# A change to a kernel

A Trainium2 kernel in raw Bass. Each change is traced through the code before it is run; then its result is given, and at the end why.

## The inputs

From the reference program:

~~~python
D_MODEL = 1024
BATCH = 1
SEQ = 512
DEPTH = 2
N_META = 16
D_MIX = D_MODEL
D_CONV = D_MIX // 2
CONV_WIDTH = 31
N_HEADS = 8
HEAD_DIM = 64
D_ATTN = N_HEADS * HEAD_DIM
N_IDX_HEADS = 8
IDX_DIM = 64
TOPK_MAX = 256
ROPE_THETA = 10000.0
Q_BLOCK = 64
POS_BLOCK = 128
LN_EPS = 1e-5
IDX_SCALE = IDX_DIM ** -0.5
IDX_W_SCALE = N_IDX_HEADS ** -0.5
DEEPNORM_ALPHA = (2.0 * DEPTH) ** 0.25
DEEPNORM_BETA = (8.0 * DEPTH) ** -0.25
IN_SIZES = [D_CONV, D_CONV, D_CONV, D_ATTN, D_ATTN, D_ATTN, D_ATTN,
            N_IDX_HEADS * IDX_DIM, IDX_DIM, N_IDX_HEADS]
D_IN = sum(IN_SIZES)
IN_SPLITS = [sum(IN_SIZES[:i + 1]) for i in range(len(IN_SIZES) - 1)]
DEPTH_2 = 1
GRID_W = 64
N_Q_HEADS = 8
N_KV_HEADS = 2
GQA_GROUP = N_Q_HEADS // N_KV_HEADS
ATTN_WIDTH = N_Q_HEADS * HEAD_DIM
KV_WIDTH = N_KV_HEADS * HEAD_DIM
Q_BLOCK_2 = 128
AXIAL_DIM = HEAD_DIM // 2
CHUNK = 128
N_GROUPS = 8
GMLP_WIDTH = 512
GROUP_DIM = GMLP_WIDTH // N_GROUPS
N_BRANCHES = 2
EPS = 1e-6
def setup_inputs(seed=0):
    out = dict(first_inputs(seed))
    for name, value in second_inputs(seed + 1).items():
        if name != "x":
            out[name + "_2"] = value
    return out
def setup_inputs(seed=0):
    import zlib
    import numpy as np
    out = dict(_drawn_inputs(seed))
    spreads = {}
    factors = {'conv_b': 8.0,
     'conv_ln_g': 8.0,
     'conv_ln_b': 8.0,
     'post_ln_g': 3.804,
     'post_ln_b': 3.414,
     'q_gain_2': 22.035,
     'k_gain_2': 8.0,
     'ln_v_gain_2': 23.06,
     'ln_v_bias_2': 57.509,
     'b_spatial_2': 22.08,
     'b_merge_2': 8.0}
    for name, (base, spread) in spreads.items():
        noise = np.random.default_rng([zlib.crc32(name.encode()), seed]).standard_normal(out[name].shape)
        drawn = base * np.exp(spread * noise) if base else spread * noise
        out[name] = __import__('jax').numpy.asarray(drawn.astype(out[name].dtype))
    for name, factor in factors.items():
        out[name] = (out[name] * factor).astype(out[name].dtype)
    return out
~~~

## The kernel

This version passes the check below. Parts that the changes do not touch are left out, as marked.

~~~python
from contextlib import ExitStack
import numpy as np
import concourse.bass as bass
from concourse import mybir
ALU = mybir.AluOpType
ACT = mybir.ActivationFunctionType
F32 = mybir.dt.float32
F32R = mybir.dt.float32r
BF16 = mybir.dt.bfloat16
P = 128
D = 1024
KD = D // P
SEQ = 512
META = 16
L = META + SEQ
# ... lines 16 to 18 left out
CT = DC // P
# ... lines 20 to 22 left out
DEPTH = 2
ALPHA = (2.0 * DEPTH) ** 0.25
LN_EPS = 1e-5
EPS = 1e-6
# ... lines 27 to 36 left out
END = [s + n for s, n in zip(START, SIZE)]
# ... lines 38 to 54 left out
def weight_stream():
# ... lines 56 to 65 left out
    def output(l, tiles):
        for n in range(2):
            for half in range(2):
                blocks.append(((l, "wo", n, half), BLOCK, (l, "wo", n, tiles[-1])))
            uses.extend((l, "wo", n, t) for t in tiles)
    def early_output(l, tiles):
        blocks.append(((l, "wo", 0, 0), BLOCK, (l, "wo", 0, 4, "conv")))
        blocks.append(((l, "wo", 1, 0), BLOCK, (l, "wo", 1, 3, "conv")))
        for n in range(2):
            blocks.append(((l, "wo", n, 1), BLOCK, (l, "wo", n, 4)))
        for n in range(2):
            uses.extend((l, "wo", n, t) for t in tiles if (n, t) < (1, 3) and t < 4)
        uses.extend([(l, "wo", 0, 4, "conv"), (l, "wo", 1, 4, "conv"), (l, "wo", 1, 3, "conv"), (l, "wo", 1, 3),
                     (l, "wo", 0, 4), (l, "wo", 1, 4)])
# ... lines 80 to 90 left out
    for l in range(DEPTH):
# ... lines 92 to 99 left out
        gates(l, "zc")
# ... lines 101 to 104 left out
    halves(l, "q", range(4))
    for name in ("vin", "u", "gb"):
        halves(l, name, range(4))
    pairs(l, "ga")
    for c in range(0, 2 * KD, 2):
        blocks.append(((l, "gm", c), BLOCK, (l, "gm", c + 1)))
        uses.extend([(l, "gm", c), (l, "gm", c + 1)])
    for d in (0, 4):
        for name in ("yb", "ya"):
            blocks.append(((l, name, d), BLOCK, (l, name, d + 3)))
        uses.extend((l, name, d + i) for i in range(4) for name in ("yb", "ya"))
    output(l, range(4))
    return blocks, uses
BLOCKS, USES = weight_stream()
NUMBER = {key: n for n, (key, _, _) in enumerate(BLOCKS)}
SPLIT_AT = {}
for _n in range(RING, len(BLOCKS)):
    _at = USES.index(BLOCKS[_n - RING][2]) + 1
    if USES[_at] in SPLIT_AT and USES[_at][1] != "wo":
        _at += 1
    SPLIT_AT.setdefault(USES[_at], []).append(_n)
V_CONVW = 0
V_CONVB = V_CONVW + DEPTH * TAP_COUNT * CT
V_CLNG = V_CONVB + DEPTH * CT
V_CLNB = V_CLNG + DEPTH * CT
V_BMERGE = V_CLNB + DEPTH * CT
V_BSPAT = V_BMERGE + 2 * KD
V_COUNT = V_BSPAT + GROUPS
def attention_items(l):
    return [(t, hd) for t in query_tiles(l) for hd in range(HEADS)]
BESIDE_INDEX = (("a", 2), ("g", 2), ("a", 3), ("g", 3))
# ... lines 136 to 160 stand in the diff
    TAPS += [(0, 11 + _i), (1, _i)]
TAPS += [(1, tap) for tap in range(TAP_COUNT - 11, TAP_COUNT)]
TAPS += [(2, tap) for tap in range(15)]
for _i in range(TAP_COUNT - 15):
# ... lines 165 to 179 stand in the diff
    first = TAPS_AHEAD
    for i, count in enumerate(TAPS_BY_ITEM):
        todo["dve"][i].append(("taps", first, first + count))
        first += count
    for t, i, forth, back in CONV_AT[l]:
# ... lines 185 to 193 stand in the diff
    for j, t in enumerate(tiles[:-1]):
        i = (j + 1) * HEADS + 1
        todo["dve_middle"][i].append(("y", "attn", t))
        todo["act"][i].append(("hi", "attn", t))
        todo["pool"][i + 1].append(("lo", "attn", t))
    for i, j, key in SPLITS_AT[l]:
        todo["act"][i].append(("split", NUMBER[(l, *key)], 0))
        todo["act"][j].append(("split", NUMBER[(l, *key)], 1))
        todo["pool"][j].append(("weights", NUMBER[(l, *key)]))
    for i, part, t, buf in OUTPUT_AT[l]:
        todo["pe"][i].append(("wo", part, t, buf))
        todo["dve"][i + 1].append(("residual", part, t))
    for t, i in POST_AT[l]:
        todo["dve"][i].append(("aggregate", t))
        todo["pool"][i].append(("deviation", "post", t))
        todo["dve"][i + 1].append(("post", t))
        if l == DEPTH - 1:
            todo["act"][i + 1].append(("square", t))
# ... lines 212 to 218 stand in the diff
Y_SLOT = {"attn": 0, "conv": 1}
SHIFT_USES = [(l, name, c) for l in range(DEPTH)
              for name, c in [("g", 0), ("g", 1)] + [("qi", c) for c in range(CT)] + [("ki", 0), ("g", 2), ("g", 3)]
              + [(name, c) for name in ("q", "k") for c in range(CT)]]
SHIFT_AT = {use: n for n, use in enumerate(SHIFT_USES)}
class Signal:
    def __init__(self, sem, counted):
        self.sem = sem
        self.counted = counted
        self.steps = {}
    def mark(self, step):
        assert step not in self.steps, step
        self.steps[step] = len(self.steps) + 1
        return self.sem
    def at(self, step):
        if self.counted is None:
            return 1
        return self.counted[step]
def build(nc, io, counted):
    with ExitStack() as ctx:
        signals = {}
        known_bufs = counted["psum"] if counted else None
        psum_of = {}
        def signal(name):
            s = Signal(ctx.enter_context(nc.semaphore(name)), counted[name] if counted else None)
            signals[name] = s
            return s
        where = [1152]
        def sb(name, shape, dtype=F32, at=None):
            size = 2 if dtype == BF16 else 4
            n = size
            for s in shape[1:]:
                n *= s
            n = -(-n // 32) * 32
            offset = where[0] if at is None else at
            if at is None:
                where[0] += n
            return nc.alloc_sbuf_tensor_at(name, shape, dtype, offset=offset)
        whi = [sb(f"w_hi{i}", [P, BLOCK], F32R) for i in range(RING)]
        RAW_AT = where[0]
        raw = [sb(f"w_raw{i}", [P, BLOCK]) for i in range(RING)]
        wlo = [sb(f"w_lo{i}", [P, BLOCK], F32R, at=RAW_AT + 4 * BLOCK * i) for i in range(RING)]
        xhi = sb("x_hi", [P, KD, L], F32R)
        xlo = sb("x_lo", [P, KD, L], F32R)
        H_AT = where[0]
        h = sb("h", [P, 5, D])
        ident = sb("ident", [P, P])
        COS_AT = where[0]
        cos = sb("cos", [P, L])
        sin = sb("sin", [P, L])
        vec = sb("vec", [P, V_COUNT])
        bmerge = sb("b_merge_half", [P, 2 * KD])
        widx = sb("w_idx", [P, 4, HEADS])
        stats = sb("stats", [P, 5, 2, 6])
        meanvar = sb("meanvar", [P, 5, 2])
        veps = sb("var_eps", [P, 16])
        rstd = sb("rstd", [P, 16])
        squares = sb("qk_squares", [P, 4, 10])
        unit = sb("qk_unit", [P, 4, 10])
# ... lines 278 to 284 stand in the diff
        u = sb("u", [P, CT, 560])
        ACC_AT = where[0]
        acc = sb("conv_acc", [P, CT, L])
        ln_g = sb("post_ln_g", [P, D], at=ACC_AT)
        ln_b = sb("post_ln_b", [P, D], at=ACC_AT + 4 * D)
        assert 2 * D <= CT * L
        zc = sb("zc", [P, CT, L])
        QI_AT = where[0]
        qi = sb("q_idx", [P, CT, L])
        za = sb("za", [P, CT, L], at=QI_AT)
        Q_AT = where[0]
        q = sb("q", [P, CT, L])
        relu = [sb(f"relu{i}", [P, L], at=Q_AT + 4 * L * i) for i in range(8)]
        K_AT = where[0]
        k = sb("k", [P, CT, L])
        xt0 = sb("x_first", [P, KD, L], at=Q_AT)
        hn = [sb("h_normed0", [P, D], at=K_AT + 4 * D), sb("h_normed1", [P, D], at=where[0])]
        v = sb("v", [P, 5, DC])
        XS_AT = where[0]
        xs = [sb(f"shifted{i}", [P, L]) for i in range(4)]
        cnorm = [None] + [sb(f"conv_normed{t}", [P, DC], at=XS_AT + 2048 * (t - 1)) for t in MAIN]
        SC_AT = where[0]
        score = sb("score", [P, SCORES])
        pt = [sb("probs_t0", [P, 640], at=SC_AT), sb("probs_t1", [P, 640], at=SC_AT + 2560),
              sb("probs_t2", [P, SEQ], at=U_AT + 128), sb("probs_t3", [P, SEQ], at=U_AT + 4 * 560 + 128)]
        pt_meta = [pt[0][0:META, SEQ:SEQ + P], pt[1][0:META, SEQ:SEQ + P],
                   sb("probs_t2_meta", [P, P], at=U_AT + 8 * 560 + 128)[0:META, :],
                   sb("probs_t3_meta", [P, P], at=U_AT + 8 * 560 + 640)[0:META, :]]
        square = sb("square", [P, D], at=SC_AT)
        KI_AT = where[0]
        ki = sb("k_idx", [P, L])
        mask = sb("mask", [P, SCORES + 16], BF16)
# ... lines 317 to 325 left out
        gain = sb("norm_gain", [P, D], at=SL_AT)
        square_early = sb("square_early", [P, D], BF16, at=TH_AT)
# ... lines 328 to 370 left out
        fgain = sb("final_gain", [P, D], at=H_AT)
        bank = {x: ctx.enter_context(nc.psum_tensor(f"psum_{x}", [P, 2, 512], F32)) for x in "ABCD"}
        def psum(use):
            name, first = known_bufs[use] if known_bufs else ("A", 0)
# ... lines 375 to 389 left out
        dve_took = signal("dve_took")
# ... lines 391 to 393 left out
        exp_made = signal("exp_made")
# ... lines 395 to 413 left out
        pool_step = signal("pool_step")
        set_up = signal("set_up")
        normed = signal("normed")
        TAKEN_BY_DVE = {"za", "zc", "fwd", "S", "wo", "xT", "vmix", "gmT", "ya", "yb", "qkT"}
        def taken(use):
            if use[1] in ("O", "O2"):
                return y_made.sem, y_made.at((use[0], "attn", use[2]))
# ... lines 421 to 423 left out
        extras = {l: attention_extras(l) for l in range(DEPTH)}
# ... lines 425 to 427 left out
        def _(sp):
            def load_weights(n):
                key, width, _ = BLOCKS[n]
# ... lines 431 to 439 left out
            def load_post_ln(l):
                sp.wait_ge(psum_full.sem, psum_full.at((l, "fwd", 4)))
                sp.dma_start(ln_g[:, :], row(io["post_ln_g"][l], D)).then_inc(ln_loaded, 16)
                sp.dma_start(ln_b[:, :], row(io["post_ln_b"][l], D)).then_inc(ln_loaded, 16)
            def load_block2():
                sp.wait_ge(psum_full.sem, psum_full.at((DEPTH - 1, "fwd", 4)))
                for dst, src in (
                    (c2[:, :, :], io["axial_cos"]), (s2[:, :, :], io["axial_sin"]),
                    (qg[:, :], row(io["q_gain_2"][0], HD)), (kg[:, :], row(io["k_gain_2"][0], HD)),
                    (fgain[:, :], row(io["final_gain_2"], D)),
                ):
                    sp.dma_start(dst, src).then_inc(block2_loaded, 16)
                sp.wait_ge(y_made.sem, y_made.at((DEPTH - 1, "conv", 4)))
                sp.dma_start(gain[:, :], row(io["norm_gain_2"][0], D)).then_inc(gain_loaded, 16)
# ... lines 454 to 487 left out
        def _(act):
# ... lines 489 to 510 left out
            def shift_buffer(use):
                n = SHIFT_AT[use]
                if n >= 4:
# ... lines 514 to 516 left out
                    elif before[1] in ("q", "k"):
# ... lines 518 to 521 left out
            def take_channels(l, name, c):
                use = (l, name, c)
                first = META if l and name in ("q", "qi") else 0
                ps, _ = halves(use, first)
# ... lines 526 to 529 left out
                elif name == "g":
                    buf = shift_buffer(use)
                    act.activation(pair(buf[:, :]), ps, ACT.Tanh, scale=0.5).then_inc(act_took.mark(use), 1)
                else:
                    dst = {"qi": qi, "q": q, "k": k}[name]
                    if name == "qi" and l == 1 and c == 0:
                        act.wait_ge(y_made.sem, y_made.at((0, "attn", 4)))
# ... lines 537 to 546 left out
            def take_index_keys(l):
                use = (l, "ki", 0)
                ps, _ = halves(use, 0)
# ... lines 550 to 576 left out
            def gate_tanh(l, name, c, half):
                use = (l, name, c, half)
                a, b = column_halves(META if l else 0)[half]
                if l == 1 and name == "zc":
                    act.wait_ge(y_made.sem, y_made.at((0, "conv", 4)))
                act.activation({"za": za, "zc": zc}[name][:, c, a:b], full(use)[:, 0, 0:b - a], ACT.Tanh, scale=0.5) \
# ... lines 583 to 591 left out
            def exps(l, i):
                t, hd = items[l][i]
                n = SIZE[t]
                act.wait_ge(dve_took.sem, dve_took.at((l, "S", t, hd)))
                act.activation(e[i % 4][0:n, 0:END[t]], e[i % 4][0:n, 0:END[t]], ACT.Exp, scale=-1.0,
                               bias=nmax[0:n, i % 4:i % 4 + 1],
                               accum_out=psums[0:n, i % 4:i % 4 + 1]).then_inc(exp_made.mark((l, i)), 1)
            def take_probs_t(l, i):
# ... lines 600 to 604 left out
                if t == 0:
                    act.activation(dst[0:META, 0:n], bank["A"][0:META, 0, 0:n], ACT.Copy).then_inc(act_took.mark(use), 1)
                elif t < 4:
                    act.activation(dst[:, 0:t * P + n], bank["A"][:, 0, 0:t * P + n], ACT.Copy) \
                        .then_inc(act_took.mark(use), 1)
                else:
                    act.activation(dst[:, 0:t * P], bank["A"][:, 0, 0:t * P], ACT.Copy)
                    act.activation(pt_meta[i % 4][:, 0:n], bank["B"][0:META, 1, 0:n], ACT.Copy) \
                        .then_inc(act_took.mark(use), 1)
            def y_hi(l, part, t):
                c = 0 if part == "conv" else CT
                j = Y_SLOT[part]
                act.wait_ge(y_made.sem, y_made.at((l, part, t)))
                act.activation(xhi[:, c:c + CT, START[t]:END[t]], yt[j][:, :, 0:SIZE[t]], ACT.Copy) \
                    .then_inc(hi_made.mark((l, part, t)), 1)
            def pair_meta(step, pair_, ks, n):
                act.activation(pair_[:, ks, 0:n], xhi[:, ks, 0:n], ACT.Copy)
                act.activation(pair_[:, ks, 32:32 + n], xlo[:, ks, 0:n], ACT.Copy) \
                    .then_inc(meta_paired.mark(step), 1)
            def conv_affine(l, t):
                use = (l, "back", t)
                ps = full(use)
                if t - 2 in query_tiles(l):
                    act.wait_ge(y_made.sem, y_made.at((l, "conv", t - 2)))
                n = SIZE[t]
                for c in range(CT):
                    at = l * CT + c
                    got = act.activation(sl[t % 2][:, c, 0:n], ps[:, 0, c * P:c * P + n], ACT.Identity,
                                         scale=vec[:, V_CLNG + at:V_CLNG + at + 1], bias=vec[:, V_CLNB + at:V_CLNB + at + 1])
                got.then_inc(act_took.mark(use), 1)
                act.wait_ge(act_took.sem, act_took.at(use))
                act.activation(th[t % 2][:, :, 0:n], sl[t % 2][:, :, 0:n], ACT.Tanh, scale=0.5) \
                    .then_inc(exp_made.mark((l, "tanh", t)), 1)
            def x_hi(l, t):
                use = (l, "xT", t)
                ps = full(use)
                n = SIZE[t]
                act.activation(xhi[:, :, START[t]:END[t]],
                               ps[:, :, :].rearrange("p a (k n) -> p (a k) n", n=P)[:, :, 0:n], ACT.Copy) \
                    .then_inc(hi_made.mark((l, "x", t)), 1)
            def squares(t, dst):
                l = DEPTH - 1
# ... lines 647 to 653 stand in the diff
                act.activation(xhi[:, 2 * c:2 * c + 2, :], xt0[:, 2 * c:2 * c + 2, :], ACT.Copy) \
                    .then_inc(hi_made.mark((0, "x0", c)), 1)
                if c == 0:
                    act.wait_ge(raw_loaded[0], 16)
                    for half in range(2):
                        a, b = half * BLOCK // 2, (half + 1) * BLOCK // 2
                        act.activation(whi[0][:, a:b], raw[0][:, a:b], ACT.Copy) \
                            .then_inc(hi_made.mark((0, "w0", half)), 1)
            split_hi(1)
            act.wait_ge(consts_loaded, 64)
            act.activation(bmerge[:, :], vec[:, V_BMERGE:V_BSPAT], ACT.Copy, scale=0.5) \
                .then_inc(small_made.mark("bmerge"), 1)
            act.wait_ge(small_made.sem, small_made.at("bmerge"))
            for l in range(DEPTH):
                if l == 0:
                    for name in ("a", "g"):
                        for c in (0, 1):
                            take_channels(l, name, c)
                            if name == "a":
                                split_hi(2 + c)
                else:
                    for c in (0, 1):
                        for name in ("a", "g"):
                            take_channels(l, name, c)
                for c in range(CT):
                    take_channels(l, "qi", c)
                take_index_keys(l)
                for i, (name, c) in enumerate(BESIDE_INDEX):
                    take_channels(l, name, c)
                    if i == 0:
                        index_weights(l)
# ... lines 685 to 693 left out
                for gate in GATES_AHEAD[:2]:
                    gate_tanh(l, *gate)
                split_hi(NUMBER[(l, "zc", 0)])
                for gate in GATES_AHEAD[2:]:
                    gate_tanh(l, *gate)
                todo = extras[l]["act"]
                n = len(items[l])
                def woven(i):
                    for op in todo[i]:
                        if op[0] in ("za", "zc"):
                            gate_tanh(l, *op)
                        elif op[0] == "affine":
                            conv_affine(l, op[1])
                        elif op[0] == "split":
                            split_hi(*op[1:])
                        elif op[0] == "square":
                            squares(op[1], square_early)
                        elif op[0] == "meta":
# ... lines 712 to 714 left out
                            pair_meta((l, part), meta_pair[1], slice(0, CT) if part == "conv" else slice(CT, KD), META)
# ... lines 716 to 727 left out
                y_hi(l, "attn", 4)
                next_blocks((l, "wo", 1, 4, "conv"))
                if l < DEPTH - 1:
                    x_hi(l, 0)
                    x_hi(l, 1)
                    next_blocks((l, "wo", 1, 3))
                    for t in (2, 3, 4):
                        x_hi(l, t)
                    next_blocks((l, "wo", 1, 4))
                else:
# ... lines 738 to 740 left out
                    next_blocks((l, "wo", 1, 3))
                    x_hi(l, 3)
                    squares(4, square)
                    next_blocks((l, "wo", 1, 4))
                    x_hi(l, 4)
            def take_rows(name, t):
# ... lines 747 to 751 left out
                elif name == "kv":
                    act.activation(qrow[t][:, 8:10, :], ps[:, 0, 0:P].rearrange("p (h d) -> p h d", d=HD), ACT.Copy)
                    act.activation(v2[:, t, :], ps[:, 0, P:2 * P], ACT.Copy).then_inc(act_took.mark(use), 1)
                elif name == "vin":
                    act.activation(vv[:, t, :], ps[:, 0, :], ACT.Gelu_apprx_tanh).then_inc(act_took.mark(use), 1)
                elif name == "u":
# ... lines 758 to 785 left out
            def exps2(i):
# ... lines 787 to 789 left out
                act.activation(e2[i % 3][:, :], psum(use)[:, 0, :], ACT.Exp, bias=nmax[:, i % 4:i % 4 + 1],
                               accum_out=psums[:, i % 4:i % 4 + 1]).then_inc(act_took.mark(use), 1)
# ... lines 792 to 798 left out
            def part_hi(part, t):
# ... lines 800 to 804 left out
                else:
                    act.wait_ge(y_made.sem, y_made.at((2, "attn", t)))
                    act.activation(attn_hi[:, :, c0:c1], yt2[t % 2][:, :].rearrange("p (c n) -> p c n", n=P), ACT.Copy) \
                        .then_inc(hi_made.mark((2, "attn", t)), 1)
# ... lines 809 to 825 left out
            for i in range(0, n, 2):
# ... lines 827 to 831 left out
                if i and i % HEADS == 0:
                    part_hi("attn", i // HEADS - 1)
# ... lines 834 to 840 left out
            part_hi("attn", 3)
# ... lines 842 to 848 left out
            next_blocks((2, "wo", 0, 0))
            for t in range(4):
                act.wait_ge(dve_took.sem, dve_took.at((2, "wo", 1, t)))
                act.activation(tg[:, 2 * t:2 * t + 2, :], h[:, t + 1, :].rearrange("p (a b) -> p a b", a=2), ACT.Square,
                               accum_out=psums[:, t:t + 1]).then_inc(exp_made.mark(("out", t)), 1)
        @block.gpsimd
        def _(pool):
            def split_lo(n):
                width = BLOCKS[n][1]
                pool.wait_ge(weights_minus.sem, weights_minus.at(n))
                pool.dma_start(wlo[n % RING][:, 0:width], io["weights"][n, :, 0:width], accum_op=ALU.add) \
                    .then_inc(weights_lo[n % RING], 16)
            def next_blocks(use):
                for n in SPLIT_AT.get(use, []):
                    split_lo(n)
            def reciprocal_deviation(step, src, n, rows, slot, scale, eps):
                pool.tensor_scalar(veps[0:rows, slot:slot + n], src, scale, eps, ALU.mult, ALU.add) \
                    .then_inc(pool_step.mark(step), 1)
                pool.wait_ge(pool_step.sem, pool_step.at(step))
                pool.tensor_tensor(rstd[0:rows, slot:slot + n], veps[0:rows, slot:slot + n],
                                   minus_half[0:rows, 0:n], ALU.pow).then_inc(rstd_made.mark(step), 1)
            def part_low(l, part, t):
                n = SIZE[t]
                c = 0 if part == "conv" else CT
                pool.wait_ge(hi_made.sem, hi_made.at((l, part, t)))
                pool.tensor_tensor(xlo[:, c:c + CT, START[t]:END[t]], yt[Y_SLOT[part]][:, :, 0:n],
                                   xhi[:, c:c + CT, START[t]:END[t]].bitcast(F32), ALU.subtract) \
                    .then_inc(part_lo.mark((l, part, t)), 1)
            def rope(use):
                l, name, c = use
                first = META if l and name == "q" else 0
                buf = xs[SHIFT_AT[use] % 4][:, first:L]
                turned = {"q": q, "k": k}[name][:, c, first:L]
                pool.wait_ge(act_took.sem, act_took.at(use))
                pool.tensor_tensor(buf, buf, sin[:, first:L], ALU.mult).then_inc(pool_step.mark((use, "sin")), 1)
                pool.tensor_tensor(turned, turned, cos[:, first:L], ALU.mult).then_inc(pool_step.mark((use, "cos")), 1)
                pool.wait_ge(pool_step.sem, pool_step.at((use, "cos")))
                pool.tensor_tensor(turned, turned, buf, ALU.add).then_inc(pool_rope.mark(use), 1)
            def ln_deviation(step, t, rows):
                pool.wait_ge(stats_made.sem, stats_made.at(step))
# ... lines 889 to 895 stand in the diff
            pool.wait_ge(set_up.sem, set_up.at("mask"))
            pool.affine_select(out=mask[0:META, MASK0_AT:MASK0_AT + META],
                               in_=mask[0:META, MASK0_AT:MASK0_AT + META], compare_op=ALU.is_ge, fill=HIDE,
                               base=0, pattern=[[-1, META]], channel_multiplier=1) \
                .then_inc(set_up.mark("mask0"), 1)
            for n in range(BY_DVE, RING):
                split_lo(n)
            pool.wait_ge(consts_loaded, 64)
            for l in range(DEPTH):
                for use in USES[USES.index((l, "a", 0)):USES.index((l, "q", 0))]:
                    next_blocks(use)
                for t in INDEX_ORDER:
                    a = SCORE_AT[t] + START[t]
                    pool.wait_ge(score_added.sem, score_added.at((l, HEADS - 1, t)))
                    pool.affine_select(out=score[:, a:a + P], in_=score[:, a:a + P], compare_op=ALU.is_ge,
                                       fill=FILL, base=0, pattern=[[-1, P]], channel_multiplier=1) \
                        .then_inc(causal_done.mark((l, "score", t)), 1)
                for use in USES[USES.index((l, "q", 0)):USES.index((l, "za", 0, 0))]:
                    if use[1] in ("q", "k"):
                        rope(use)
                    next_blocks(use)
                pool.wait_ge(act_took.sem, act_took.at((l, "v", 0)))
                pool.tensor_tensor(v[0:META, 0, :], v[0:META, 0, :], e[3][0:META, 0:DC], ALU.add) \
                    .then_inc(pool_step.mark((l, "v", 0)), 1)
                for t in MAIN:
                    a = SCORE_AT[t] + START[t]
                    pool.wait_ge(mask_made.sem, mask_made.at((l, t)))
                    pool.affine_select(out=mask[:, a:a + P], in_=mask[:, a:a + P], compare_op=ALU.is_ge,
                                       fill=HIDE, base=0, pattern=[[-1, P]], channel_multiplier=1) \
                        .then_inc(causal_done.mark((l, "mask", t)), 1)
                split_lo(NUMBER[(l, "zc", 0)])
                for ops in extras[l]["pool"]:
                    for op in ops:
                        if op[0] == "deviation":
                            ln_deviation((l, *op[1:]), op[2], SIZE[op[2]])
                        elif op[0] == "weights":
                            split_lo(op[1])
                        elif op[0] == "clear":
                            pool.wait_ge(psum_full.sem, psum_full.at((l, "back", 0)))
                            pool.memset(meta_pair[1][:, :, :].bitcast(F32), 0.0).then_inc(set_up.mark("meta"), 1)
                        elif op[0] == "input":
# ... lines 937 to 939 left out
                part_low(l, "attn", 4)
                next_blocks((l, "wo", 1, 4, "conv"))
# ... lines 942 to 944 left out
                next_blocks((l, "wo", 1, 3))
# ... lines 946 to 948 left out
                next_blocks((l, "wo", 1, 4))
            def unit_scale(name, t):
# ... lines 951 to 953 left out
                pool.tensor_scalar(squares[:, t, h0:h1], squares[:, t, h0:h1], 1.0 / HD, EPS, ALU.mult, ALU.add) \
# ... lines 955 to 966 left out
            for t in range(4):
                pool.wait_ge(stats_made.sem, stats_made.at((2, "v", t)))
                reciprocal_deviation((2, "v", t), meanvar[:, t, 1:2], 1, P, 12 + t, 1.0, EPS)
# ... lines 970 to 977 left out
            next_blocks((2, "wo", 0, 0))
            for t in range(4):
                pool.wait_ge(exp_made.sem, exp_made.at(("out", t)))
                reciprocal_deviation(("out", t), psums[:, t:t + 1], 1, P, t, 1.0 / D, EPS)
        @block.tensor
        def _(pe):
# ... lines 984 to 997 left out
            def weights(n):
                if 0 < n < BY_DVE:
                    pe.wait_ge(first_lo.sem, first_lo.at(n))
                elif n:
# ... lines 1002 to 1018 left out
            def pieces_of(l, name):
                (a, m), (_, b) = column_halves(META if l and name in ("zc", "za", "q", "qi") else 0)
# ... lines 1021 to 1027 left out
            def gate_half(l, name, c, half, buf):
                use = (l, name, c, half)
                w, cols, at = channel_weights(l, name, c)
                _, a, b = pieces_of(l, name)[half]
# ... lines 1032 to 1069 left out
            def logits(uses, banks, qs, ks_of, hd, t):
# ... lines 1071 to 1075 left out
                for i, (a, b) in enumerate(pieces):
# ... lines 1077 to 1082 left out
            def index_scores(l, hd):
                pe.wait_ge(rope_made.sem, rope_made.at((l, "ki", "copy")))
                pe.wait_ge(rope_made.sem, rope_made.at((l, "qi", hd // 2)))
                for t in INDEX_ORDER:
                    uses = [(l, "idx", hd + odd, t) for odd in range(2)]
                    if t == 4:
                        banks = [claim(use, "CD"[odd]) for odd, use in enumerate(uses)]
                    else:
                        buf = {3: index_buf[0], 2: "C", 1: "D"}[t]
                        banks = [claim(use, buf, (odd,)) for odd, use in enumerate(uses)]
                    logits(uses, banks, qi, ki, hd, t)
            def attention_logits(l, i):
# ... lines 1095 to 1099 left out
                banks = [claim(use, "CD"[odd], (0,) if t < 4 else (0, 1)) for odd, use in enumerate(uses)]
                logits(uses, banks, q, k[:, hd // 2, :], hd, t)
            def turn_probs(l, i):
# ... lines 1103 to 1105 left out
                main = claim(use, "A", (0,))
                if t == 4:
                    claim(use, "B", (1,))
# ... lines 1109 to 1114 left out
                else:
                    meta = bank["B"][0:META, 1, 0:n]
                pe.transpose(meta, src[0:n, 0:META], ident[0:n, 0:n]).then_inc(psum_full.mark(use), 1)
            def probs_times_v(l, i):
# ... lines 1119 to 1121 left out
                ps = claim(use, "B", (0,)) if hd == 0 else bank["B"]
# ... lines 1123 to 1163 left out
            def output_half(l, n, half, t, ps):
                part = ("conv", "attn")[half]
                pe.wait_ge(part_lo.sem, part_lo.at((l, part, t)))
                w = [block_[:, :].rearrange("p (k c) -> p k c", k=4) for block_ in weights(NUMBER[(l, "wo", n, half)])]
# ... lines 1168 to 1178 left out
            def output_rows(l, n, t, buf, bank_=1):
                use = (l, "wo", n, t)
                ps = claim(use, buf, (bank_,))[:, 0, :]
                mm = output_half(l, n, 0, t, ps)
                if (n, t) == (1, 3):
                    mm.then_inc(psum_full.mark((l, "wo", 1, 3, "conv")), 1)
                output_half(l, n, 1, t, ps).then_inc(psum_full.mark(use), 1)
            def output_conv(l, n):
                ps = claim((l, "wo", n, 4), OUTPUT_BANK[n], (1,))[:, 0, :]
                output_half(l, n, 0, 4, ps).then_inc(psum_full.mark((l, "wo", n, 4, "conv")), 1)
            def output_attn(l, n):
                output_half(l, n, 1, 4, bank[OUTPUT_BANK[n]][:, 1, :]).then_inc(psum_full.mark((l, "wo", n, 4)), 1)
            def x_ready(l, t):
                pe.wait_ge(dve_took.sem, dve_took.at((l, "xT", t)))
            for l in range(DEPTH):
                if l == 0:
                    uses = [(0, "a", c) for c in (0, 1)]
                    banks = [claim(use, next_buf("AB")) for use in uses]
                    w, cols, _ = channel_weights(0, "a", 0)
# ... lines 1198 to 1243 left out
                for i, (name, c) in enumerate(BESIDE_INDEX):
# ... lines 1245 to 1254 left out
                todo = extras[l]["pe"]
                n = len(items[l])
                for gate, buf in zip(GATES_AHEAD, GATE_BANKS_AHEAD):
                    gate_half(l, *gate, buf)
                def woven(i):
                    for op in todo[i]:
                        if op[0] in ("za", "zc"):
                            gate_half(l, *op, "AB"[op[1] % 2])
                        elif op[0] == "fwd":
                            turn_conv(l, *op[1:])
                        elif op[0] == "back":
                            turn_conv_back(l, *op[1:])
                        elif op[0] == "wo":
# ... lines 1268 to 1287 left out
                output_rows(l, 1, 3, "A", 0)
# ... lines 1289 to 1294 left out
            SPARE = "B", (1,)
# ... lines 1296 to 1334 left out
            def turn_probs2(i):
                t, hd = items2[i]
                use = (2, "PT2", t, hd)
                ps = claim(use, "A", (i % 2,))
# ... lines 1339 to 1342 left out
            def probs_times_v2(i):
                t, hd = items2[i]
                ps = claim((2, "O2", t), "B", (0,)) if hd == 0 else bank["B"]
# ... lines 1346 to 1397 left out
            for d in range(KD):
                branch("yb", d, None if d else "C")
                if d == 0:
                    for t in range(4):
                        pe.wait_ge(lo_made.sem, lo_made.at((2, "attn", t)))
                branch("ya", d)
            for half in range(2):
                for t in range(4):
                    def merged(kt):
                        pe.wait_ge(lo_made.sem, lo_made.at((2, "y", kt)))
                    rows((2, "wo", half, t), NUMBER[(2, "wo", half, 0)], x, P * t, 2,
                         waits=merged if half + t == 0 else None)
        @block.vector
        def _(dve):
# ... lines 1412 to 1421 left out
            def conv(l, first, last):
# ... lines 1423 to 1489 left out
            def conv_stats(l, t):
                ps = full((l, "fwd", t))
                n = SIZE[t]
                step = (l, "conv", t)
# ... lines 1494 to 1496 left out
            def conv_norm(l, t):
                use = (l, "fwd", t)
                n = SIZE[t]
                dve.wait_ge(stats_made.sem, stats_made.at((l, "conv", t)))
                dve.wait_ge(rstd_made.sem, rstd_made.at((l, "conv", t)))
                dve.tensor_scalar(cnorm[t][0:n, :], psum(use)[0:n, 0, :], meanvar[0:n, t, 0:1], rstd[0:n, t:t + 1],
                                  ALU.subtract, ALU.mult).then_inc(dve_took.mark(use), 1)
            def masked_logits(l, i):
# ... lines 1505 to 1512 left out
                elif i == 3:
# ... lines 1514 to 1523 left out
            def normalise(l, i):
# ... lines 1525 to 1527 left out
                dve.reciprocal(rsums[0:n, i % 4:i % 4 + 1], psums[0:n, i % 4:i % 4 + 1]).then_inc(rsum_made.mark((l, i)), 1)
# ... lines 1529 to 1532 left out
            def gate(l, name, c, half):
                use = (l, name, c, half)
                a, b = column_halves(META if l else 0)[half]
                dst = {"za": za, "zc": zc}[name][:, c, a:b]
# ... lines 1537 to 1539 left out
            def y_part(l, part, t):
# ... lines 1541 to 1546 left out
                if part == "attn":
                    use = (l, "O", t)
                    ps = full(use)
                    _, middle = column_halves(META if l else 0)[0]
                    dve.wait_ge(dve_took.sem, dve_took.at((l, "za", CT - 1, 0 if END[t] <= middle else 1)))
# ... lines 1552 to 1554 left out
                else:
# ... lines 1556 to 1560 left out
                    _, middle = column_halves(META if l else 0)[0]
                    dve.wait_ge(dve_took.sem, dve_took.at((l, "zc", CT - 1, 0 if END[t] <= middle else 1)))
                    dve.scalar_tensor_tensor(dst, z, 0.25, zc[:, :, START[t]:END[t]], ALU.mult, ALU.mult) \
                        .then_inc(y_made.mark((l, part, t)), 1)
            def residual(l, half, t):
                use = (l, "wo", half, t)
# ... lines 1567 to 1610 left out
                dve.tensor_tensor(xlo[:, :, START[t]:END[t]], src, xhi[:, :, START[t]:END[t]].bitcast(F32),
                                  ALU.subtract).then_inc(dve_took.mark(use), 1)
            for c in range(4):
                dve.wait_ge(hi_made.sem, hi_made.at((0, "x0", c)))
                dve.tensor_tensor(xlo[:, 2 * c:2 * c + 2, :], xt0[:, 2 * c:2 * c + 2, :],
                                  xhi[:, 2 * c:2 * c + 2, :].bitcast(F32), ALU.subtract) \
                    .then_inc(lo_made.mark((0, "x0", c)), 1)
                if c < 2:
                    a, b = c * BLOCK // 2, (c + 1) * BLOCK // 2
                    dve.wait_ge(hi_made.sem, hi_made.at((0, "w0", c)))
                    dve.tensor_tensor(wlo[0][:, a:b], raw[0][:, a:b], whi[0][:, a:b].bitcast(F32), ALU.subtract) \
                        .then_inc(lo_made.mark((0, "w0", c)), 1)
            for n in range(1, BY_DVE):
                dve.wait_ge(hi_made.sem, hi_made.at(("w", n)))
                dve.tensor_tensor(wlo[n][:, :], raw[n][:, :], whi[n][:, :].bitcast(F32), ALU.subtract) \
                    .then_inc(first_lo.mark(n), 1)
            dve.wait_ge(consts_loaded, 64)
            dve.wait_ge(set_up.sem, set_up.at("mask0"))
            for l in range(DEPTH):
                gate_conv_input(l, 0)
                conv(l, 0, 11)
                gate_conv_input(l, 1)
                conv(l, 11, 19)
                for c, last in enumerate((24, 29, 34, 37)):
                    rope(l, "qi", c)
                    conv(l, (19, 24, 29, 34)[c], last)
                rope(l, "ki", 0)
                for i, last in enumerate((44, 51, 57, 62)):
                    conv(l, (37, 44, 51, 57)[i], last)
                    add_scores(l, 2 * i)
                    if i == 1:
                        gate_conv_input(l, 2)
# ... lines 1643 to 1649 stand in the diff
                        if op[0] in ("za", "zc"):
                            gate(l, *op)
                        elif op[0] == "taps":
# ... lines 1653 to 1660 stand in the diff
                            aggregate(l, op[1])
                        elif op[0] == "post":
                            post_norm(l, op[1])
                        else:
                            y_part(l, *op[1:])
                for op in GATES_AHEAD[:2]:
                    gate(l, *op)
                masked_logits(l, 0)
                masked_logits(l, 1)
                normalise(l, 0)
                normalise(l, 1)
                for i in range(0, n, 2):
# ... lines 1673 to 1678 stand in the diff
                        y_part(l, *op[1:])
                    woven(i)
                    woven(i + 1)
                y_part(l, "attn", 4)
                if l < DEPTH - 1:
                    residual(l, 1, 3)
                    aggregate(l, 3)
                    x_lo(l, 0)
                    x_lo(l, 1)
                    post_norm(l, 3)
                    residual(l, 0, 4)
                    x_lo(l, 2)
                    residual(l, 1, 4)
                    aggregate(l, 4)
                    post_norm(l, 4)
                    x_lo(l, 3)
                else:
                    second_input(1)
                    second_input(2)
                    x_lo(l, 1)
                    residual(l, 1, 3)
                    aggregate(l, 3)
                    post_norm(l, 3)
                    residual(l, 0, 4)
                    x_lo(l, 2)
                    second_input(3)
                    residual(l, 1, 4)
                    aggregate(l, 4)
                    post_norm(l, 4)
                    x_lo(l, 3)
                    second_input(4)
# ... lines 1710 to 1813 left out
            def normalise2(i):
                t, hd = items2[i]
                dve.wait_ge(act_took.sem, act_took.at((2, "S2", t, hd)))
                dve.reciprocal(rsums[:, i % 4:i % 4 + 1], psums[:, i % 4:i % 4 + 1]).then_inc(rsum_made.mark((2, i)), 1)
# ... lines 1818 to 1820 left out
            def attn2_part(t):
                use = (2, "O2", t)
                dve.wait_ge(psum_full.sem, psum_full.at((2, "PV2", t, HEADS - 1)))
                if t >= 2:
                    dve.wait_ge(lo_made.sem, lo_made.at((2, "attn", t - 2)))
                dve.tensor_tensor(yt2[t % 2][:, :].rearrange("p (c n) -> p c n", n=P),
                                  psum(use)[:, 0, :].rearrange("p (c n) -> p c n", n=P),
                                  sga[:, :, P * t:P * t + P], ALU.mult).then_inc(y_made.mark((2, "attn", t)), 1)
            def attn2_lo(t):
                dve.wait_ge(hi_made.sem, hi_made.at((2, "attn", t)))
                c0, c1 = P * t, P * t + P
                dve.tensor_tensor(attn_lo[:, :, c0:c1], yt2[t % 2][:, :].rearrange("p (c n) -> p c n", n=P),
                                  attn_hi[:, :, c0:c1].bitcast(F32), ALU.subtract).then_inc(lo_made.mark((2, "attn", t)), 1)
# ... lines 1834 to 1846 left out
            def last_residual(half, t):
                use = (2, "wo", half, t)
# ... lines 1849 to 1925 left out
def pack_weights(i):
    sizes = [512, 512, 512, 512, 512, 512, 512, 512, 64, 8]
    names = ["a", "g", "zc", "q", "k", "v", "za", "qi", "ki", "wi"]
    at = dict(zip(names, np.cumsum([0] + sizes)))
    names2 = ["q", "kv", "ga", "u", "vin", "gb", "gm"]
    at2 = dict(zip(names2, np.cumsum([0, 512, 256, 512, 512, 512, 512])))
    out = np.empty((len(BLOCKS), P, BLOCK), np.asarray(i["w_in"]).dtype)
    for n, (key, _, _) in enumerate(BLOCKS):
        l, name, x = key[0], key[1], key[2]
        if l < DEPTH:
            w = i["w_in"][l]
            if name == "wo":
                out[n] = half_block(i["w_out"][l], key[3], 512 * x)
            elif name == "v":
                out[n] = half_block(w, x, at["v"])
            elif name == "ki":
# ... lines 1942 to 1944 left out
        else:
            w = i["w_in_2"][0]
            if name == "wo":
                out[n] = half_block(i["w_out_2"][0], key[3], 512 * x)
            elif name in ("ya", "yb"):
                out[n] = half_block(i["w_proj_attn_2" if name == "ya" else "w_proj_gmlp_2"][0], 0, P * x)
            elif name in ("q", "vin", "u", "gb"):
# ... lines 1952 to 1962 left out
def kernel(**inputs):
# ... lines 1964 to 1980 left out
    def program(counted):
# ... lines 1982 to 1984 left out
        io["out"] = nc.dram_tensor("out_0", (1, SEQ, D), F32, kind="ExternalOutput").ap()
        return nc, build(nc, io, counted)
    _, counted = program(None)
# ... lines 1988 to 1991 left out
~~~

## The check

Each version is built for the chip and then run in the instruction-level simulator with its race detector on. The run must end, and the outputs must be finite and agree with the reference within bounds. A version can fail by a data race, a semaphore race, a deadlock, NaN or inf, wrong values, a read of memory that it has not written, or a refusal by the build. The simulator fills memory that was never written with NaN and refuses most reads of bytes that still belong to an earlier tile. The race detector takes semaphore waits and drains, with what follows from them, as order. Queue order serves between TensorE's matmuls and transposes, except in the row-tile case below; on another engine it does not order a compute instruction's write after an earlier compute instruction's read, whatever the distance. It also counts as data races, when nothing orders them, two engines on one PSUM bank and 32-partition quadrant, reads included; two matmuls from different row tiles of one tiling mode into one bank and quadrant; and two Pool instructions in which different Q7 cores both read or both write the same 16 partitions, the cores being counted from each operand's start partition. A wait on an engine's compute instruction covers its earlier compute instructions. Most reads of SBUF or PSUM bytes last written under another tensor's name are refused, padding included.

## Change 1, to the kernel above

~~~diff
--- before.py
+++ after.py
@@ -136,25 +136,26 @@
 INDEX_ORDER = (4, 3, 2, 1)
 GATES_AHEAD = (("za", 0, 0), ("za", 1, 0), ("za", 0, 1), ("za", 1, 1))
 GATE_BANKS_AHEAD = ("A", "B", "C", "D")
+GATE_ITEMS = (0, 1, 2, 3, 4, 4, 5, 6, 6, 7, 8, 9)
 GATES_AT = (("za", 2, 0), ("za", 3, 0), ("za", 2, 1), ("za", 3, 1),
             ("zc", 0, 0), ("zc", 1, 0), ("zc", 0, 1), ("zc", 1, 1),
             ("zc", 2, 0), ("zc", 3, 0), ("zc", 2, 1), ("zc", 3, 1))
 CONV_AT = {
-    0: ((0, 12, "D", "C"), (1, 14, "B", "C"), (2, 16, "D", "C"), (3, 18, "B", "C"), (4, 20, "D", "C")),
-    1: ((1, 12, "D", "C"), (2, 14, "B", "C"), (3, 16, "D", "C"), (4, 18, "B", "C")),
+    0: ((0, 10, "D", "C"), (1, 12, "B", "C"), (2, 14, "D", "C"), (3, 16, "B", "C"), (4, 18, "D", "C")),
+    1: ((1, 10, "D", "C"), (2, 12, "B", "C"), (3, 14, "D", "C"), (4, 16, "B", "C")),
 }
 OUTPUT_AT = {
-    0: ((19, 0, 0, "A"), (21, 0, 1, "B"), (24, 1, 0, "A"), (25, 1, 1, "B"), (27, 0, 2, "A"), (30, 1, 2, "A"),
+    0: ((17, 0, 0, "A"), (19, 0, 1, "B"), (23, 1, 0, "A"), (24, 1, 1, "B"), (27, 0, 2, "A"), (29, 1, 2, "A"),
         (35, 0, 3, "A")),
-    1: ((19, 0, 1, "A"), (21, 0, 2, "B"), (23, 1, 1, "A"), (25, 1, 2, "A"), (29, 0, 3, "A")),
+    1: ((17, 0, 1, "A"), (19, 0, 2, "B"), (21, 1, 1, "A"), (23, 1, 2, "A"), (27, 0, 3, "A")),
 }
-META_AT = ((18, "attn"), (19, "conv"))
-POST_AT = {0: ((0, 26), (1, 30), (2, 34)), 1: ((1, 26), (2, 28))}
+META_AT = ((16, "attn"), (16, "conv"))
+POST_AT = {0: ((0, 26), (1, 28), (2, 34)), 1: ((1, 22), (2, 26))}
 OUTPUT_CONV_AT = {0: 39, 1: 31}
 OUTPUT_BANK = ("A", "B")
 SPLITS_AT = {
-    0: ((0, 1, ("zc", 2)), (2, 3, ("wo", 0, 0)), (6, 7, ("wo", 1, 0)), (10, 11, ("wo", 0, 1)), (19, 21, ("wo", 1, 1))),
-    1: ((0, 1, ("zc", 2)), (2, 3, ("wo", 0, 0)), (6, 7, ("wo", 1, 0)), (10, 11, ("wo", 0, 1)), (16, 18, ("wo", 1, 1))),
+    0: ((0, 1, ("zc", 2)), (2, 3, ("wo", 0, 0)), (5, 6, ("wo", 1, 0)), (8, 9, ("wo", 0, 1)), (19, 19, ("wo", 1, 1))),
+    1: ((0, 1, ("zc", 2)), (2, 3, ("wo", 0, 0)), (5, 6, ("wo", 1, 0)), (8, 9, ("wo", 0, 1)), (17, 17, ("wo", 1, 1))),
 }
 TAPS = [(0, tap) for tap in range(11)]
 for _i in range(TAP_COUNT - 11):
@@ -165,15 +166,15 @@
     TAPS += [(2, 15 + _i), (3, _i)]
 TAPS += [(3, tap) for tap in range(TAP_COUNT - 15, TAP_COUNT)]
 TAPS_AHEAD = 86
-TAPS_BY_ITEM = (3, 3, 3, 3, 3, 3, 3, 3, 4, 4, 3, 3)
+TAPS_BY_ITEM = (4, 3, 4, 3, 5, 4, 5, 4, 3, 3)
 assert TAPS_AHEAD + sum(TAPS_BY_ITEM) == len(TAPS)
 def attention_extras(l):
     tiles = list(query_tiles(l))
     n = len(attention_items(l))
-    todo = {engine: [[] for _ in range(n)] for engine in ("pe", "act", "dve_middle", "dve", "pool")}
+    todo = {engine: [[] for _ in range(n)] for engine in ("pe", "act", "dve_early", "dve_middle", "dve", "pool")}
     for gate in GATES_AHEAD[2:]:
         todo["dve"][0].append(gate)
-    for i, gate in enumerate(GATES_AT):
+    for i, gate in zip(GATE_ITEMS, GATES_AT):
         todo["pe"][i].append(gate)
         todo["act"][i].append(gate)
         todo["dve"][i + 1].append(gate)
@@ -185,9 +186,9 @@
         todo["pe"][i].append(("fwd", t, forth))
         todo["dve"][i + 1].append(("stats", t))
         todo["pool"][i + 1].append(("deviation", "conv", t))
-        todo["dve"][i + 2].append(("norm", t))
+        todo["dve_early"][i + 2].append(("norm", t))
         todo["pe"][i + 3].append(("back", t, back))
-        todo["act"][i + 3].append(("affine", t))
+        todo["act"][i + 4].append(("affine", t))
         todo["dve"][i + 5].append(("y", "conv", t))
         todo["act"][i + 5].append(("hi", "conv", t))
         todo["pool"][i + 5].append(("lo", "conv", t))
@@ -212,7 +213,7 @@
             todo["pool"][i + 1].append(("input", t))
     todo["pe"][OUTPUT_CONV_AT[l]].append(("wo conv", 0))
     if l == 0:
-        todo["pool"][17].append(("clear", 0))
+        todo["pool"][14].append(("clear", 0))
         for i, part in META_AT:
             todo["act"][i].append(("meta", part))
     return todo
@@ -278,7 +279,7 @@
         minus_half = sb("minus_half", [P, 16])
         top8 = sb("top8", [P, 4, 8])
         nmax = sb("neg_max", [P, 4])
-        psums = sb("prob_sums", [P, 4])
+        psums = sb("prob_sums", [P, 8])
         rsums = sb("prob_rsums", [P, 4])
         BLOCK2_AT = where[0]
         U_AT = where[0]
@@ -647,7 +648,7 @@
                 act.wait_ge(normed.sem, normed.at((l, "h", t)))
                 if t > 1:
                     act.wait_ge(exp_made.sem, exp_made.at((2, "in", t - 1)))
-                act.activation(dst[:, :], h[:, t, :], ACT.Square, accum_out=psums[:, t - 1:t]) \
+                act.activation(dst[:, :], h[:, t, :], ACT.Square, accum_out=psums[:, t + 3:t + 4]) \
                     .then_inc(exp_made.mark((2, "in", t)), 1)
             for c in range(4):
                 act.wait_ge(xt0_loaded[c], 16)
@@ -889,7 +890,7 @@
                 reciprocal_deviation(step, meanvar[0:rows, t, 1:2], 1, rows, t, 1.0, LN_EPS)
             def input_deviation(t):
                 pool.wait_ge(exp_made.sem, exp_made.at((2, "in", t)))
-                reciprocal_deviation((2, "in", t), psums[:, t - 1:t], 1, P, 8 + t, 1.0 / D, EPS)
+                reciprocal_deviation((2, "in", t), psums[:, t + 3:t + 4], 1, P, 8 + t, 1.0 / D, EPS)
             pool.memset(u[:, :, 0:PAD], 0.0).then_inc(set_up.mark("pad"), 1)
             pool.memset(minus_half[:, :], -0.5).then_inc(set_up.mark("half"), 1)
             pool.memset(mask[0:META, MASK0_AT:MASK0_AT + META], 0.0).then_inc(set_up.mark("mask"), 1)
@@ -1643,7 +1644,7 @@
                 gate_conv_input(l, 3)
                 topk(l)
                 conv(l, 62, TAPS_AHEAD)
-                middle, todo = extras[l]["dve_middle"], extras[l]["dve"]
+                early, middle, todo = extras[l]["dve_early"], extras[l]["dve_middle"], extras[l]["dve"]
                 n = len(items[l])
                 def woven(i):
                     for op in todo[i]:
@@ -1653,8 +1654,6 @@
                             conv(l, *op[1:])
                         elif op[0] == "stats":
                             conv_stats(l, op[1])
-                        elif op[0] == "norm":
-                            conv_norm(l, op[1])
                         elif op[0] == "residual":
                             residual(l, *op[1:])
                         elif op[0] == "aggregate":
@@ -1673,6 +1672,8 @@
                     if i + 2 < n:
                         masked_logits(l, i + 2)
                         masked_logits(l, i + 3)
+                        for op in early[i]:
+                            conv_norm(l, op[1])
                         normalise(l, i + 2)
                         normalise(l, i + 3)
                     for op in middle[i] + middle[i + 1]:
~~~

### Trace

1. The diff, in order.
- GATE_ITEMS places the twelve GATES_AT on items 0 to 9. They use buffers A and B, `exp_made` and `dve_took`.
- CONV_AT moves two items earlier. OUTPUT_AT moves up to two earlier. META_AT becomes 16 and 16. POST_AT changes. SPLITS_AT moves some ring-slot splits.
- TAPS_BY_ITEM shrinks to ten items.
- A list `dve_early` is added and takes "norm". "affine" moves to i+4. "clear" moves to pool 14.
- `psums` grows to 8 columns, and `squares` and `input_deviation` use column t+3.
- The DVE loop runs `conv_norm` from `early[i]` between `masked_logits` and `normalise`.

2. Are all taps still issued? 4+3+4+3+5+4+5+4+3+3 = 38, and the old list is 24+4+4+3+3+3... recounted: eight 3s, two 4s, two 3s = 38. The assert holds. The last taps are at dve 9 and the first `fwd` is at pe 10, so the accumulator is finished in the earlier pair.

3. Can `early[i]` lose a norm? The DVE loop reads only even indices. The conv items are 10, 12, 14, 16, 18 (layer 0) and 10, 12, 14, 16 (layer 1). The norms sit at 12 to 20, all even, and i+2 < n holds for n = 40 and 32. Every norm is issued once.

4. Does a norm precede its inputs? For tile 0, stats are at dve 11 and the deviation at pool 11. The norm in iteration 12 still has both waits, `stats_made` and `rstd_made`. Before the deviation, pool 10 waits for hi of attn at act 9, which waits for y in DVE iteration 8. No later DVE work is needed. The last one, tile 4 of layer 0, has stats 19 and norm 20, the same spacing. `back` at pe 13 follows the norm of iteration 12.

5. Do the gates hang over bank reuse? PE uses `"AB"[op[1] % 2]`.
- Item 0: A. Item 1: B. Item 2: A. Item 3: B. Item 4: A and B. Item 5: A. Item 6: B and A. Item 7: B. Item 8: A. Item 9: B.
- The second gate at pe 4 needs the B gate of item 3, taken at dve 4. Item 5 needs the A gate of item 4, taken at dve 5, and its tanh at act 4. Item 6 needs dve 6 for A. Item 7 needs dve 7.
- DVE iteration 4 first needs logits 6 and 7 and exps 6 and 7, then `woven(4)`. None of the printed DVE steps up to gate 4 needs a PE result of `woven(4)` beyond the first gate, already issued.
- For item 5, act 4 needs the item 4 gates, issued before pe 5. A cycle would need ACT to wait in that iteration for PE work behind `woven(5)`. The placement of `turn_probs` against `woven` on PE, and of `take_probs_t` on ACT, is left out. The printed lines show no cycle, and this stays the main uncertainty.

6. Do the conv banks collide or hang? Back results go to C at pe 13, 15, 17, 19, 21, with affines at act 14, 16, 18, 20, 22. So pe 15 waits for act 14, which needs only pe 13 of its own chain. Forward results: D at 10, 14, 18 with norms 12, 16, 20; B at 12, 16 with norms 14, 18. The output in B at 19 follows norm 18. The last gate in B is pe 9, taken at dve 10, before 12.

7. Are `sl` and `th` overwritten while read? `conv_affine` waits for y of t-2. For tile 2 of layer 0 the affine is act 18 and y of tile 0 is dve 15. The y of tile 0 at dve 15 needs the tanh of act 14. ACT's `y_hi` at 15 comes after it. No circular wait.

8. Are the output inputs ready?
- Layer 0: tile 0 has conv lo 15 and attn lo 10, output 17. Tile 1 has 17 and 18, output 19. Tile 2 has 19 and 26, output 27. Tile 3 has attn lo 34, output 35.
- Layer 1: tile 1 has 15 and 10, output 17. Tile 2 has 17 and 18, output 19. Tile 3 has 26, output 27.
- `output_half` waits on `part_lo` in any case. Output order by (n, t) is unchanged.
- Output A in layer 1 at 21 and 23: the residual of 21 is at dve 22. Layer 0 at 27 and 29: the residual is at 28.

9. Does `aggregate` come after both residuals? Layer 1 tile 1 has residuals 18 and 22, aggregate 22; the residual is appended first, so it precedes it. Tile 2: 20 and 24, then 26. Layer 0: tile 0 has 18 and 24, then 26; tile 1 has 20 and 25, then 28; tile 2 has 28 and 30, then 34. Each is in order.

10. Do the weight splits wait on later work? RING is left out. The old placement is consistent with four slots: `wo 1 0` then replaces `za 2`, last used at pe 3, split at 5; `wo 0 1` replaces `zc 0`, last used at pe 6, split at 8; `wo 1 1` replaces `zc 2`, last used at pe 9, split at 19 or 17. First use of `wo 1 1` is pe 23 or 21. With both halves at one item, ACT issues half 0 then 1, and pool waits on `weights_minus`.

11. Is the meta clear safe now that it precedes pool's conv lo of tile 0? It waits for `psum_full` of `back` 0, issued at pe 13. The address of `meta_pair[1]` is left out; that wait names the reader it depends on. Meta pairs at act 16 follow hi conv 0 (15) and lo conv 0 (pool 15), and precede output 17. The waits in the meta branch are left out.

12. `psums`: could squares clobber softmax sums? `squares` now writes columns 4 to 7, while `exps` writes columns 0 to 3, so the earlier squares at act 23 and 27 touch nothing that `normalise` reads. Pool reads t+3, the column just written, behind `exp_made`. In bytes, 16 and 32 both pad to 32, so no address moves.

13. `square_early` lies on `th`. In layer 1 the last `th` reader is y of conv 4 at dve 21. ACT's `y_hi` at 21 waits on that `y_made`, and the first square is act 23. Post norm tile 1 is dve 23, and ACT 23 waits on `normed`. The post-LN loads overwrite `conv_acc` only after `fwd` 4 (pe 16), still guarded.

14. Forecast: the moved steps keep their named waits. The riskiest access is the gate reuse of A and B inside one item, closed by the bank claim against `dve_took`, with a hidden interleave as residual deadlock risk. The new `psums` columns remove an overlap that the earlier post steps would create. A pass is expected.

Verdict before the run: it passes the check (chance of passing: 80 in 100).

### Result

The version passed the check. It also gave the right result on a Trainium2 chip.

## Why change 1 passed

A near version failed with a data race:

~~~text
RaceCondition: Single-core race (core 0)
WRITE(prob_sums_79) without proper synchronization with prior op READ(prob_sums_79) which is Pool instruction #163, but this WRITE is only synchronized with Pool instructions through #162.
Prior Instruction I-2220 :  PL TensorScalarPtr wait:S[exp_made]>=108 out=[dt.float32@var_eps_72_set+9:[[16, 128], [1, 1]]] in=[dt.float32@prob_sums_79_set:[[4, 128], [1, 1]], 0.0009765625, 0.000001] op0=AluOpType.mult reverse0=False op1=AluOpType.add reverse1=False apply_transpose=False is_tensor_scalar_addr=False is_scalar_tensor_tensor=False is_tensor_tensor_scan=False negate_second_output=False  update:S[pool_step]++1
[cut]
~~~

From that version to this one:

~~~diff
--- before.py
+++ after.py
@@ -280,5 +280,5 @@
         top8 = sb("top8", [P, 4, 8])
         nmax = sb("neg_max", [P, 4])
-        psums = sb("prob_sums", [P, 4])
+        psums = sb("prob_sums", [P, 8])
         rsums = sb("prob_rsums", [P, 4])
         BLOCK2_AT = where[0]
@@ -649,5 +649,5 @@
                 if t > 1:
                     act.wait_ge(exp_made.sem, exp_made.at((2, "in", t - 1)))
-                act.activation(dst[:, :], h[:, t, :], ACT.Square, accum_out=psums[:, t - 1:t]) \
+                act.activation(dst[:, :], h[:, t, :], ACT.Square, accum_out=psums[:, t + 3:t + 4]) \
                     .then_inc(exp_made.mark((2, "in", t)), 1)
             for c in range(4):
@@ -891,5 +891,5 @@
             def input_deviation(t):
                 pool.wait_ge(exp_made.sem, exp_made.at((2, "in", t)))
-                reciprocal_deviation((2, "in", t), psums[:, t - 1:t], 1, P, 8 + t, 1.0 / D, EPS)
+                reciprocal_deviation((2, "in", t), psums[:, t + 3:t + 4], 1, P, 8 + t, 1.0 / D, EPS)
             pool.memset(u[:, :, 0:PAD], 0.0).then_inc(set_up.mark("pad"), 1)
             pool.memset(minus_half[:, :], -0.5).then_inc(set_up.mark("half"), 1)
~~~

The change moves layer 1's `POST_AT` from `((1, 26), (2, 28))` to `((1, 22), (2, 26))`, so ACT squares tile 1 at item 23 instead of 27. Layer 1 has 32 items, and `exps` still writes `psums` column `i % 4`. With four columns the tile 1 sum goes to column 0, which item 28 also writes. `exps` waits only on `dve_took` of its own logits, and no printed line ties that to Pool's read.

The near version's message shows this read: the output `var_eps_72_set+9` is slot 8 + t with t = 1, the factor 0.0009765625 is `1.0 / D`, and the input is column 0 of `prob_sums`. The unordered write is not named; it is likely the `exps` of item 28.

`psums[:, t + 3:t + 4]` in both `squares` and `input_deviation`, with `[P, 8]`, puts these sums in columns 4 to 7. No `exps` write reaches them, and `exp_made` orders Pool's read after the square.

In the earlier kernel the late placement likely protected column 0: item 28's `exps` was issued ahead of item 27's square, if ACT leads by two items as DVE does. ACT's loop is left out. The deciding rule is the check's and the message's: a write needs synchronization with an earlier read on another engine.

The trace in hindsight. The forecast was right. Step 12 decided it: columns 4 to 7 against 0 to 3. On overwriting, step 12 named only the reader in `normalise`; it named Pool's read only as coming after the square. The near run failed on Pool's read in `input_deviation`, which the same disjoint columns close. Step 14 ranked gate reuse as riskiest and gave the `psums` overlap one sentence, without its write-after-read form.

Recounted and sound: 38 taps, gate banks, conv items, residual order, and 16 and 32 bytes both padding to 32. Step 5 rested on the left-out ACT and PE loops, step 10 on a guessed `RING` of four, and step 11 on a left-out address and meta branch. The pass settles those doubts for this version: no deadlock over gates or splits, and no race at the meta clear.

To carry over. When a step that borrows a column of a rotating scratch buffer moves earlier, list the later writers of that column and check that each waits for the borrowed value's last reader on the other engine. If none does, confirm that the new columns are disjoint at both the write and the read.
